# A change to a kernel

A Trainium2 kernel in Tile. Each change is traced through the code before it is run; then its result is given, and at the end why.

## The inputs

From the reference program:

~~~python
D_MODEL = 1024
BATCH = 1
SEQ = 256
DEPTH = 1
N_META = 16
DN_HEADS = 4
DN_HEAD_DIM = 128
DN_WIDTH = DN_HEADS * DN_HEAD_DIM
DN_CONV = 4
DN_CHUNK = 64
SB_HEADS = 8
SB_HEAD_DIM = 64
SB_WIDTH = SB_HEADS * SB_HEAD_DIM
SB_BLOCK = 128
N_BRANCH = 2
IN_COLS = 4 * DN_WIDTH + 2 * DN_HEADS + 3 * SB_WIDTH + N_BRANCH * D_MODEL
SPLIT_POINTS = [3 * DN_WIDTH, 4 * DN_WIDTH, 4 * DN_WIDTH + DN_HEADS, 4 * DN_WIDTH + 2 * DN_HEADS,
                4 * DN_WIDTH + 2 * DN_HEADS + 3 * SB_WIDTH]
COL_DN_V0 = 2 * DN_WIDTH
COL_SB_V0 = 4 * DN_WIDTH + 2 * DN_HEADS + 2 * SB_WIDTH
N_GROUPS = 4
EXPERTS_PER_GROUP = 8
TOP_K_IN_GROUP = 2
EXPERT_FF = 256
DEEPNORM_ALPHA = (2.0 * DEPTH) ** 0.25
DEEPNORM_BETA = (8.0 * DEPTH) ** -0.25
LN_EPS = 1e-5
RMS_EPS = 1e-6
DEPTH_2 = 2
N_MIXERS = 3
N_HEADS = 8
HEAD_DIM = D_MODEL // N_HEADS
ROT_DIM = HEAD_DIM // 4
ROPE_THETA = 500000.0
MOBA_BLOCK = 256
MOBA_TOPK = 3
Q_CHUNK = 16
POOL_WINDOWS = (2, 4, 8, 16)
CONV_WIDTH = 3
def setup_inputs(seed=0):
    out = dict(first_inputs(seed))
    for name, value in second_inputs(seed + 1).items():
        if name != "x":
            out[name + "_2"] = value
    return out
def setup_inputs(seed=0):
    import zlib
    import numpy as np
    out = dict(_drawn_inputs(seed))
    spreads = {}
    factors = {'b_gate': 8.0,
     'dn_norm_g': 7.009,
     'router_group_b': 8.0,
     'router_expert_b': 8.0,
     'norm_mix_2': 4.647,
     'norm_final_2': 22.976,
     'norm_mlp_2': 7.479,
     'pool_scale_2': 8.0}
    for name, (base, spread) in spreads.items():
        noise = np.random.default_rng([zlib.crc32(name.encode()), seed]).standard_normal(out[name].shape)
        drawn = base * np.exp(spread * noise) if base else spread * noise
        out[name] = __import__('jax').numpy.asarray(drawn.astype(out[name].dtype))
    for name, factor in factors.items():
        out[name] = (out[name] * factor).astype(out[name].dtype)
    return out
~~~

## The kernel

This version passes the check below. Parts that the changes do not touch are left out, as marked.

~~~python
from contextlib import ExitStack
import numpy as np
import concourse.bass as bass
import concourse.tile as tile
from concourse import mybir
from concourse.bass import ds
from concourse._compat import with_exitstack
F32 = mybir.dt.float32
F32R = mybir.dt.float32r
I32 = mybir.dt.int32
AF = mybir.ActivationFunctionType
OP = mybir.AluOpType
AX = mybir.AxisListType
PSUM = bass.MemoryType.PSUM
D = 1024
SEQ = 256
META = 16
T = META + SEQ
H = 4
# ... lines 20 to 30 stand in the diff
WINDOWS = (2, 4, 8, 16)
def _consts():
    p = np.arange(128)
    i = p[None, :]
    j = p[:, None]
    parts = {}
    parts["ident"] = np.eye(128)
    parts["ones"] = np.ones((128, 128))
    parts["strict"] = np.where(i > j, 1.0, 0.0)
    tri = np.where(i <= j, 0.0, NEG)
    parts["causal"] = np.concatenate([tri, np.zeros((128, 128)), tri], axis=1)
    parts["iota"] = np.broadcast_to(np.arange(32.0) - 1000.0, (128, 32))
    parts["iota8"] = np.broadcast_to(np.arange(8.0), (128, 8))
    parts["rev4"] = np.broadcast_to(4.0 - np.arange(4.0), (128, 4))
    parts["eid"] = np.broadcast_to(np.concatenate([np.arange(32) // 4, np.arange(32) % 4]).astype(float), (128, 64))
    fr = np.float32(500000.0) ** (-np.arange(0, 32, 2, dtype=np.float32) / np.float32(32.0))
    parts["freq"] = np.broadcast_to(fr[None].astype(np.float32), (128, 16))
# ... lines 48 to 69 left out
    parts["hmask"] = (np.arange(4)[None, :] == j // 32).astype(float)
    off, o = {}, 0
    for n, a in parts.items():
        off[n] = (o, a.shape[1])
        o += a.shape[1]
    arr = np.concatenate([np.asarray(a, np.float32) for a in parts.values()], axis=1)
    return np.ascontiguousarray(arr), off
_CARR, _COFF = _consts()
_NPERM = _COFF["nincl"][0]
def _pool_matrix():
    t = np.arange(SEQ)
    m = np.zeros((128, 4, 272), np.float32)
    for g, w in enumerate(WINDOWS):
        cnt = np.minimum(t + 1, w).astype(np.float32)
        inside = (t[:, None] <= t[None, :]) & (t[:, None] > t[None, :] - w)
        f = np.where(inside, np.float32(1.0) / cnt[None, :], 0.0) - np.eye(SEQ)
# ... lines 86 to 98 left out
_VCOLS = {}
# ... lines 100 to 116 left out
def host_arrays(inp):
# ... lines 118 to 123 left out
    dnh = np.zeros((128, 2), np.float32)
# ... lines 125 to 135 left out
    a["pos"] = np.ascontiguousarray(f["positions_2"].reshape(2, 128).T)
# ... lines 137 to 158 left out
    ab = np.zeros((1024, 36), np.float32)
# ... lines 160 to 167 left out
    wexp = np.empty((8, 12, 128, 4, 512), np.float32)
    wexp[:, :8, :, :, :256] = gt.transpose(0, 2, 3, 1, 4)
    wexp[:, :8, :, :, 256:] = up.transpose(0, 2, 3, 1, 4)
    dn = f["expert_w_down"][0].reshape(8, 4, 2, 128, 2, 512)
    wexp[:, 8:] = dn.transpose(0, 4, 2, 3, 1, 5).reshape(8, 4, 128, 4, 512)
    a["wexp"] = wexp
# ... lines 174 to 179 left out
        return np.concatenate(o, axis=0)
    pw = f["pool_w_2"][0].reshape(4, 2, 128, 2, 128).transpose(2, 0, 3, 1, 4).reshape(1, 128, 2048)
    qkv = xst(f["attn_w_qkv_2"][0]).reshape(6, 2, 128, 2048)[[0, 2, 1, 3, 4, 5]].reshape(12, 128, 2048)
    a["poolm"] = _pool_matrix()
    post = [qkv, pair(wst(f["attn_w_o_2"][0]), 2), mlp(f["mlp_w_up_2"][0], f["mlp_w_down_2"][0]),
            pw, mlp(f["mlp_w_up_2"][1], f["mlp_w_down_2"][1])]
    a["wpost"] = np.ascontiguousarray(np.concatenate(post, axis=0))
    return a
@with_exitstack
def tile_hybrid_block(ctx: ExitStack, tc: tile.TileContext, A, out, dump=None, stop=99):
    nc = tc.nc
    V, S, G, PE = nc.vector, nc.scalar, nc.gpsimd, nc.tensor
    dump = dump or (lambda *a: None)
    perm = ctx.enter_context(tc.tile_pool(name="perm", bufs=1))
# ... lines 194 to 199 stand in the diff
    wsm = perm.tile([128, 576], F32, name="wsm")
    def C(n, p=slice(0, 128)):
        o, w = _COFF[n]
        return cst[p, o:o + w] if o < _NPERM else cpre[p, o - _NPERM:o - _NPERM + w]
    def col(n, i):
        o, _ = _VCOLS[n]
        return colv[:, o + i:o + i + 1]
    def row(n, pool, tag="row"):
        o, w = _ROWS[n]
        t = pool.tile([128, w], F32, tag=tag, name="row_" + n)
        src = A["rowv"]
        nc.sync.dma_start(t, bass.AP(tensor=src.tensor, offset=src.offset + o, ap=[[0, 128], [1, w]]))
        return t
# ... lines 213 to 216 left out
    def split_into(hi, lo, src, sub=None):
        S.copy(hi, src)
        (sub or V).tensor_tensor(lo, src, hi.bitcast(F32), op=OP.subtract)
    class Stream:
        def __init__(self, dram, n_chunks):
            self.dram, self.i, self.n, self.raw, self.q, self.got = dram, 0, n_chunks, [], [], 0
        def load(self, n):
            while self.got < min(n, self.n):
                self.raw.append(load_chunk(self.dram, self.got))
                self.got += 1
        def split(self):
            i, q = divmod(self.i, 2)
            self.i += 1
            if q == 0:
# ... lines 231 to 237 stand in the diff
        def ahead(self):
            while self.i < 2 * self.n and len(self.q) < 2:
                self.split()
        def half(self):
            self.ahead()
            return self.q.pop(0)
    def ws_half(stream, m0, nk, xh, xl, width, fn, newbank):
        wh, wl = stream.half()
        for q in range(8 // nk):
            p = newbank()
            for k in range(nk):
                o = (q * nk + k) * 128
                PE.matmul(p[:, :width], wh[:, o:o + 128], xh[:, k, :], start=k == 0, stop=False)
# ... lines 251 to 265 left out
    def rsqrt(x, shape):
# ... lines 267 to 270 left out
        ti = small.tile([128, n], I32, tag=f"rs_i{n}", name="rs_i")[:P]
        V.tensor_scalar(ti, x.bitcast(I32), 1, None, op0=OP.arith_shift_right)
        V.tensor_scalar(y.bitcast(I32), ti, -1.0, float(0x5F1FFFF9), op0=OP.mult, op1=OP.add)
        V.tensor_tensor(t, y, y, op=OP.mult)
        V.tensor_tensor(t, t, x, op=OP.mult)
        V.scalar_tensor_tensor(z, t, -RS_A, y, op0=OP.add, op1=OP.mult)
        V.tensor_tensor(t, z, z, op=OP.mult)
        V.tensor_tensor(t, t, x, op=OP.mult)
        V.tensor_scalar(y, t, RS_Q[0], RS_Q[1], op0=OP.mult, op1=OP.add)
        V.tensor_tensor(y, y, t, op=OP.mult)
        V.scalar_tensor_tensor(y, y, RS_Q[2], z, op0=OP.add, op1=OP.mult)
        return y
    def rsqrt1(x):
        P = x.shape[0]
        ti = small.tile([128, 1], I32, tag="r1_i", name="r1_i", bufs=4)[:P]
        y, z, t = [small.tile([128, 1], F32, tag=f"r1_{k}", name="r1", bufs=4)[:P] for k in "yzt"]
        V.tensor_scalar(ti, x.bitcast(I32), 1, None, op0=OP.arith_shift_right)
        V.tensor_scalar(y.bitcast(I32), ti, -1.0, float(0x5F1FFFF9), op0=OP.mult, op1=OP.add)
        V.scalar_tensor_tensor(t, y, x, y, op0=OP.mult, op1=OP.mult)
        V.scalar_tensor_tensor(z, t, -RS_A, y, op0=OP.add, op1=OP.mult)
        V.scalar_tensor_tensor(t, z, x, z, op0=OP.mult, op1=OP.mult)
        V.tensor_scalar(y, t, RS_Q[0], RS_Q[1], op0=OP.mult, op1=OP.add)
        V.tensor_tensor(y, y, t, op=OP.mult)
        V.scalar_tensor_tensor(y, y, RS_Q[2], z, op0=OP.add, op1=OP.mult)
# ... lines 295 to 307 left out
    px = ctx.enter_context(ExitStack())
    pre = px.enter_context(tc.tile_pool(name="pre", bufs=1))
    ps = ctx.enter_context(tc.tile_pool(name="ps", bufs=8, space=PSUM))
    mixx = px.enter_context(ExitStack())
    mix = mixx.enter_context(tc.tile_pool(name="mix", bufs=1, side="right"))
# ... lines 313 to 315 left out
    nc.sync.dma_start(m_sb, A["meta"])
    for c in range(2):
        nc.sync.dma_start(h0[:, c, :], A["x"][c * 128:(c + 1) * 128, :])
    nc.sync.dma_start(colv, A["colv"])
    nc.sync.dma_start(cst, A["cst"][:, :_NPERM])
    wpre = Stream(A["wpre"], len(PRE_ORDER) // 2)
    wpre.load(1)
    nc.sync.dma_start(wsm, A["wsm"])
    wpre.load(2)
    cpre = pre.tile([128, _CARR.shape[1] - _NPERM], F32, name="cpre")
    nc.sync.dma_start(cpre, A["cst"][:, _NPERM:])
    wpre.load(3)
    gdn = row("dn_norm_g", pre, "gdn")
    eb = pre.tile([128, 2, D], F32, tag="g1", name="eb")
    for q in range(2):
        src = A["rowv"]
        nc.sync.dma_start(eb[:, q, :], bass.AP(tensor=src.tensor, offset=src.offset + q * D, ap=[[0, 128], [1, D]]))
    ident = C("ident")
    hh = pre.tile([128, 8, T], F32R, tag="hh", name="hh")
    hl = pre.tile([128, 8, T], F32R, tag="hl", name="hl")
    pk = [bank("pk") for _ in range(8)]
    for src, a, n in ((m_sb, 0, 16), (h0[:, 0, :], 16, 128), (h0[:, 1, :], 144, 128)):
        mu, r = ln_stats(src)
        V.tensor_scalar(src, src, mu, r, op0=OP.subtract, op1=OP.mult)
        for k in range(8):
            PE.transpose(pk[k][:, a:a + n], src[:, k * 128:(k + 1) * 128], ident[:n, :n])
# ... lines 342 to 351 left out
    for c in range(2):
        for q in range(2):
            G.tensor_tensor(h0[:, c, :], h0[:, c, :], eb[:, q, :], op=OP.add if q else OP.mult)
# ... lines 355 to 360 left out
    cv = lambda m: (cq, kT, cvv)[m // 4][:, m % 4, :]
    def dn_evac(m, p):
# ... lines 363 to 367 left out
        S.activation(cv(m), ac, AF.Tanh)
        V.scalar_tensor_tensor(cv(m), cv(m), 1.0, ac, op0=OP.add, op1=OP.mult)
# ... lines 370 to 392 left out
    def invert(At, n, levels, nm):
# ... lines 394 to 397 left out
        bc = lambda m: C(m)[:, None, :].to_broadcast([128, n, 128])
        t0 = mix.tile([128, W], F32, tag=f"inv_t{n}", name="inv_t", bufs=2)
        G.tensor_tensor(w3(t0), w3(At), bc("lev1"), op=OP.mult)
# ... lines 401 to 406 left out
        for s in levels:
            last = s == levels[-1]
            Bt = mix.tile([128, W], F32, tag=f"inv_t{n}", name="inv_b", bufs=2)
            G.tensor_tensor(w3(Bt), w3(At), bc(f"lev{s}"), op=OP.mult)
# ... lines 411 to 427 left out
    def delta():
# ... lines 429 to 450 left out
        for i, (a, b) in enumerate(CH):
            p = bank()
            prow.append(p)
            for h in range(4):
                PE.transpose(p[:b - a, HS[h]], kT[:, h, a:b], ident)
            for h in range(4):
                S.activation(junk(b - a), p[:b - a, HS[h]], AF.Square, accum_out=ssk[:b - a, i * 4 + h:i * 4 + h + 1])
# ... lines 458 to 460 left out
        for i, (a, b) in enumerate(CH):
# ... lines 462 to 480 left out
        G.memset(zz, 0.0)
        for q in (0, 32, 96):
            qs = slice(q, q + 4)
            V.tensor_tensor(zz[qs].rearrange("p (h c) -> p h c", c=32)[:, :, :16],
                            C("zmask")[qs].rearrange("p (h c) -> p h c", c=32)[:, :, :16],
                            st[qs, None, 0:16].to_broadcast([4, 4, 16]), op=OP.mult)
        pz = bank()
        PE.matmul(pz[:, 0:128], C("sel3")[:, 1:2].to_broadcast([128, 128]), zz, start=True, stop=True)
        PE.matmul(pz[:, 128:131], zz, C("sel3"), start=True, stop=True)
# ... lines 490 to 492 left out
        V.scalar_tensor_tensor(dm, pz[:, 0:128], mcol[:, 1:2], C("nincl_m"), op0=OP.subtract, op1=OP.add)
        S.activation(dm, dm, AF.Exp)
        V.tensor_tensor(dm, dm, C("strict_m"), op=OP.mult)
        yield
        mk = mix.tile([128, 128], F32, name="mk")
        G.memset(mk, 0.0)
        G.tensor_copy(mk.rearrange("p (h c) -> p h c", c=32)[:, :, :16], kT[:, :, :16])
        edl = mix.tile([128, 2, 4], F32, name="edl")
        di = {}
        for c in range(2):
# ... lines 503 to 509 left out
            for h in range(4):
                V.scalar_tensor_tensor(di[c][:, HS[h]], pd[:, HS[h]], pc[c][:, 32 + h:33 + h], C("nincl"),
# ... lines 512 to 520 left out
        for c in range(2):
            a = META + c * 128
            ds_ = mix.tile([128, 512], F32, tag="inv_u4", name="dstr", bufs=2)
            G.tensor_tensor(v3(ds_), v3(di[c]), C("strict")[:, None, :].to_broadcast([128, 4, 128]), op=OP.mult)
# ... lines 525 to 531 left out
            gens.append(invert(At, 4, (2, 4, 8, 16, 32, 64), f"{c}"))
# ... lines 533 to 542 left out
        for h in range(4):
            sq = mix.tile([128, T], F32, tag="cacc", name="sq", bufs=3)
            S.activation(sq, cq[:, h, :], AF.Square)
            for c in range(2):
                PE.matmul(pn[:, c * 4 + h:c * 4 + h + 1], sq[:, META + c * 128:META + c * 128 + 128],
                          C("ones")[:, 0:1], start=True, stop=True)
        V.tensor_scalar(rq, pn[:, :8], 1e-6, None, op0=OP.add)
        rq = rsqrt(rq, (128, 8))
        V.tensor_scalar(rq, rq, float(128.0 ** -0.5), None, op0=OP.mult)
        yield
        mv_ = mix.tile([128, 128], F32, name="mvt")
        G.memset(mv_, 0.0)
        G.tensor_copy(mv_.rearrange("p (h c) -> p h c", c=32)[:, :, :16], cvv[:, :, :16])
# ... lines 556 to 569 left out
        while live:
# ... lines 571 to 581 left out
        V.tensor_tensor(v3(vb), vd[:, None, :].to_broadcast([128, 4, 128]),
                        C("hmask")[:, :, None].to_broadcast([128, 4, 128]), op=OP.mult)
# ... lines 584 to 590 left out
        for c in range(2):
# ... lines 592 to 627 left out
            for h in range(4):
                S.activation(junk(128), oraw[:, c, HS[h]], AF.Square, accum_out=ss[:, h:h + 1])
# ... lines 630 to 638 left out
        ofin.append(oraw)
    ofin = []
    def stick(j, sb):
        vrow = mix.tile([128, 3, 128], F32, tag="sbv", name="sbv", bufs=2)
        p = bank()
        for i, (a, b) in enumerate(CH):
# ... lines 645 to 654 left out
        for h in range(2):
            V.scalar_tensor_tensor(zs[:, h, :], zz_[h][:, :416], 0.125, C("sbmask"), op0=OP.mult, op1=OP.add)
        S.activation(e, zs, AF.Abs)
        S.activation(e, e, AF.Exp, scale=-1.0)
        S.activation(e, e, AF.Ln, bias=1.0)
        yield
        V.scalar_tensor_tensor(e, zs, 0.0, e, op0=OP.max, op1=OP.add)
# ... lines 662 to 665 left out
        G.tensor_tensor(zs, zs, e, op=OP.subtract)
# ... lines 667 to 672 left out
        for h in range(2):
            pt = bank()
            for i, a in enumerate((16, 160, 288)):
                PE.transpose(pt[:, HS[i]], zs[:, h, a:a + 128], ident)
            for i, a in enumerate((0, 144)):
# ... lines 678 to 690 left out
    def fill():
        sb = None
        pz2 = [None, None]
        for kind, m in FILL:
            if kind == "sb":
# ... lines 696 to 698 left out
                if m % 3 == 2:
                    sticks.append(stick(m // 3, sb))
            elif kind == "z":
# ... lines 702 to 704 left out
                if m == 3:
                    for c in range(2):
# ... lines 707 to 709 left out
                        G.tensor_tensor(v3(zr[:, c, :]), v3(zr[:, c, :]), gdn[:, None, :].to_broadcast([128, 4, 128]),
# ... lines 711 to 718 left out
    for n, m in enumerate(DN_ORDER):
# ... lines 720 to 722 left out
        if n in DN_STEPS:
            next(M)
    m_on = f_on = True
    while m_on or f_on or sticks:
# ... lines 727 to 730 left out
        if sticks and next(sticks[0], "end") == "end":
            sticks.pop(0)
    oraw = ofin[0]
    for c in range(2):
        V.tensor_tensor(oraw[:, c, :], oraw[:, c, :], zr[:, c, :], op=OP.mult)
        p = bank()
        for h in range(4):
            PE.transpose(p[:, HS[h]], oraw[:, c, HS[h]], ident)
        split_into(odh[:, :, c * 128:(c + 1) * 128], odl[:, :, c * 128:(c + 1) * 128], v3(p))
    mixx.close()
    rowp = ctx.enter_context(tc.tile_pool(name="rowp", bufs=2, side="right", reuse_waits="tile"))
    r2x = ctx.enter_context(ExitStack())
    ring2 = r2x.enter_context(tc.tile_pool(name="ring2", bufs=N_RING2, side="right", reuse_waits="tile"))
    exq = []
# ... lines 745 to 760 stand in the diff
    def sb_evac(m, p):
        V.scalar_tensor_tensor(gT(8 + m), gT(8 + m), 1.0, p[:, :SEQ], op0=OP.add, op1=OP.mult)
    def dn_merge(m, p):
        V.scalar_tensor_tensor(gT(m), gT(m), 1.0, p[:, :SEQ], op0=OP.add, op1=OP.mult)
        G.tensor_tensor(gT(m), gT(m), gT(8 + m), op=OP.add)
        S.activation(mh[:, m, :], gT(m), AF.Copy, scale=0.5)
        V.scalar_tensor_tensor(ml[:, m, :], gT(m), 0.5, mh[:, m, :].bitcast(F32), op0=OP.mult, op1=OP.subtract)
    wpre.ahead()
    for i in range(4):
        prefetch(i // 2)
        ws_half(wpre, 2 * i, 4, osh, osl, SEQ, sb_evac, bank)
    for i in range(4):
        prefetch(2 + i // 2)
        ws_half(wpre, 2 * i, 4, odh, odl, SEQ, dn_merge, bank)
    pw = {}
    for n in range(2):
        pw[n] = [bank(), bank()]
        for k0 in range(0, 8, 2):
            prefetch(4 + n * 4 + k0 // 2)
# ... lines 780 to 786 left out
    def accs():
        return [[bank("acc") for _ in range(2)] for _ in range(2)]
    evac_i = [0]
    def evac(dst, src):
        evac_i[0] += 1
        if evac_i[0] % 2:
            S.copy(dst, src)
        else:
            V.tensor_copy(dst, src)
    def transposed(src, newbank=bank2):
        ps4 = [newbank() for _ in range(4)]
        for c in range(2):
            for k in range(8):
                PE.transpose(ps4[k // 2][:, (k % 2) * 256 + c * 128:(k % 2) * 256 + c * 128 + 128],
                             src[:, c, k * 128:(k + 1) * 128], ident)
        return [ps4[k // 2][:, (k % 2) * 256:(k % 2 + 1) * 256] for k in range(8)]
    def normalise(src, before):
        for c in range(2):
            before(c)
            mu, r = ln_stats(src[:, c, :])
            if c == 0:
                V.tensor_scalar(src[:, c, :], src[:, c, :], mu, r, op0=OP.subtract, op1=OP.mult)
            else:
                nm = small.tile([128, 1], F32, tag="nm", name="nm")
                V.scalar_tensor_tensor(nm, mu, -1.0, r, op0=OP.mult, op1=OP.mult)
                S.activation(src[:, c, :], src[:, c, :], AF.Identity, bias=nm, scale=r)
    def affine(i, dst, src, g, b):
        if i % 2:
            V.tensor_scalar(dst, src, g, b, op0=OP.mult, op1=OP.add)
        else:
            S.activation(dst, src, AF.Identity, bias=b, scale=g)
    mx = ctx.enter_context(ExitStack())
    ring3[0] = mx.enter_context(tc.tile_pool(name="ring3", bufs=N_RING3, reuse_waits="tile"))
    moe = mx.enter_context(tc.tile_pool(name="moe", bufs=1, reuse_waits="tile"))
    rb = row("rb", moe, "rb")
# ... lines 822 to 828 left out
    lT = moe.tile([36, SEQ], F32, name="lT")
# ... lines 830 to 833 left out
    L = moe.tile([128, 2, 36], F32, name="L")
    V.tensor_tensor(L, pl2[:, :72].rearrange("p (c n) -> p c n", n=36),
                    rb[:, None, :].to_broadcast([128, 2, 36]), op=OP.add)
    def rt(shape, name, dt=F32, **kw):
        return moe.tile([128] + shape, dt, name=name, **kw)
    def tt(o, a, b, op):
        V.tensor_tensor(o, a, b, op=op)
    gm = rt([2, 1], "gm")
    V.tensor_reduce(gm, L[:, :, 0:4], axis=AX.X, op=OP.max)
    gd = rt([2, 4], "gd")
    tt(gd, L[:, :, 0:4], gm.to_broadcast([128, 2, 4]), OP.subtract)
    goh = rt([2, 4], "goh")
    V.scalar_tensor_tensor(goh, gd, -(2.0 ** -25), C("rev4")[:, None, :].to_broadcast([128, 2, 4]),
                           op0=OP.is_ge, op1=OP.mult)
    gm2 = rt([2, 1], "gm2")
    V.tensor_reduce(gm2, goh, axis=AX.X, op=OP.max)
    tt(goh, goh, gm2.to_broadcast([128, 2, 4]), OP.is_equal)
    g48 = goh[:, :, :, None].to_broadcast([128, 2, 4, 8])
    sl_ = rt([2, 4, 8], "sl")
    tt(sl_, L[:, :, 4:36].rearrange("p c (g e) -> p c g e", e=8), g48, OP.mult)
    sel = rt([2, 8], "sel")
    V.tensor_reduce(sel, sl_.rearrange("p c g e -> p c e g"), axis=AX.X, op=OP.add)
    top = rt([2, 8], "top")
    tix = rt([2, 8], "tix", mybir.dt.uint32)
# ... lines 858 to 861 left out
    tf = rt([2, 2, 1], "tf")
    V.tensor_copy(tf[:, :, :, 0], tix[:, :, 0:2])
    oh = rt([2, 2, 8], "oh")
    for c in range(2):
        tt(oh[:, c], C("iota8")[:, None, :].to_broadcast([128, 2, 8]), tf[:, c].to_broadcast([128, 2, 8]), OP.is_equal)
    m8 = rt([2, 8], "m8")
    tt(m8, oh[:, :, 0, :], oh[:, :, 1, :], OP.add)
    msk = rt([2, 4, 8], "msk")
# ... lines 870 to 872 left out
    PE.matmul(pr[:, 0:64], C("strict"), msk_, start=True, stop=False)
    PE.matmul(pr[:, 32:64], C("ones"), msk_[:, 0:32], start=False, stop=True)
    rk = rt([2, 32], "rk")
    V.scalar_tensor_tensor(rk.rearrange("p c e -> p (c e)"), msk_, -1000.0, pr[:, :64], op0=OP.mult, op1=OP.add)
    def one_hot(g):
        t = moe.tile([128, 2, 128], F32, tag="G", name="G", bufs=2)
        tt(t.rearrange("p c (e j) -> p c e j", j=CAP), C("iota")[:, None, None, :].to_broadcast([128, 2, 4, CAP]),
           rk[:, :, g * 4:(g + 1) * 4, None].to_broadcast([128, 2, 4, CAP]), OP.is_equal)
# ... lines 881 to 883 left out
    PE.matmul(pc_[:, 0:32], C("ones"), msk_[:, 0:32], start=True, stop=False)
    PE.matmul(pc_[:, 0:32], C("ones"), msk_[:, 32:64], start=False, stop=True)
    ge_ = rt([2, 4], "ge")
    S.activation(ge_, gd, AF.Exp)
    gs = rt([2, 1], "gs")
    V.tensor_reduce(gs, ge_, axis=AX.X, op=OP.add)
    w2 = rt([2, 2, 1], "w2")
    tt(w2[:, :, 1, :], top[:, :, 1:2], top[:, :, 0:1], OP.subtract)
    S.activation(w2[:, :, 1, :], w2[:, :, 1, :], AF.Exp)
    wd = rt([2, 1], "wd")
# ... lines 894 to 899 left out
    cmb = rt([2, 4, 8], "cmb")
    tt(cmb, m8[:, :, None, :].to_broadcast([128, 2, 4, 8]), g48, OP.mult)
    cmb_ = cmb.rearrange("p c g e -> p c (g e)")
    cnt = rt([32], "cnt")
    nb = rt([32], "nb")
    ci = rt([32], "ci")
    cx = rt([32], "cx")
    ctr = rt([1], "ctr")
    n_ext = moe.tile([1, 1], I32, name="n_ext")
    def count_blocks():
        V.tensor_copy(cnt, pc_[:, 0:32])
        V.tensor_scalar(nb, cnt, float(CAP), None, op0=OP.is_gt)
        for m_ in range(2, SEQ // CAP):
# ... lines 913 to 951 stand in the diff
        for k0 in range(0, 8, 4):
            p = bank2()
            for k in range(k0, k0 + 4):
                for c in range(2):
                    PE.matmul(p[:, (k - k0) * 128:(k - k0 + 1) * 128], h0[:, c, k * 128:(k + 1) * 128], Gt[:, c, :],
                              start=c == 0, stop=c == 1)
            for k in range(k0, k0 + 4):
                affine(k, xt[:, k, :], p[:, (k - k0) * 128:(k - k0 + 1) * 128], col("ln1g", k), col("ln1b", k))
        return xt
# ... lines 961 to 968 stand in the diff
        off = rt([32], "xoff")
        V.tensor_scalar(off, cx, ctr, float(CAP), op0=OP.subtract, op1=OP.mult)
        V.tensor_scalar(off, off, float(-CAP), None, op0=OP.add)
        jk = rt([32], "xjk")
        who = rt([2], "xwho")
        for q in range(2):
            V.scalar_tensor_tensor(jk, act, 1.0, C("eid")[:, q * 32:(q + 1) * 32], op0=OP.mult, op1=OP.mult,
                                   accum_out=who[:, q:q + 1])
        whoi = moe.tile([1, 2], I32, name="xwhoi")
# ... lines 978 to 992 stand in the diff
            V.scalar_tensor_tensor(jk, act, 1.0, cmb_[:, c, :], op0=OP.mult, op1=OP.mult, accum_out=s1[:, c, 1:2])
            V.tensor_scalar(gx[:, c, :], C("iota"), s1[:, c, 0:1], None, op0=OP.is_equal)
            V.tensor_scalar(gxc[:, c, :], gx[:, c, :], s1[:, c, 1:2], None, op0=OP.mult)
        px_ = bank2()
        for k in range(8):
# ... lines 998 to 1012 stand in the diff
                w = weights(k // 2)
            PE.matmul(pg[:CAP, :], xx[:, k, :], w[:, (k % 2) * 512:(k % 2 + 1) * 512], start=k == 0, stop=k == 7)
        hid = moe.tile([128, 256], F32, tag="hid", name="xhid", bufs=2)[:CAP]
        S.activation(hid, pg[:CAP, :256], AF.Silu)
        V.tensor_tensor(hid, hid, pg[:CAP, 256:], op=OP.mult)
        pt = bank2()
        for q in range(2):
            PE.transpose(pt[:, q * CAP:(q + 1) * CAP], hid[:, q * 128:(q + 1) * 128], ident[:CAP, :CAP])
        hT = rt([2, CAP], "xhT")
        S.copy(hT.rearrange("p q s -> p (q s)"), pt[:, :2 * CAP])
        for n in range(2):
            ys = moe.tile([128, 512], F32, tag="ys", name="xys", bufs=2)[:CAP]
            w = weights(4 + n)
            py = bank2()
            for q in range(2):
                PE.matmul(py[:CAP, :], hT[:, q, :], w[:, q * 512:(q + 1) * 512], start=q == 0, stop=q == 1)
            S.copy(ys, py[:CAP, :])
# ... lines 1030 to 1035 stand in the diff
        for c in range(2):
            for a in pend:
                scatter(*a, c)
        pend.clear()
# ... lines 1040 to 1049 stand in the diff
        tt(gc.rearrange("p c (e j) -> p c e j", j=CAP), Gt.rearrange("p c (e j) -> p c e j", j=CAP),
           cmb.rearrange("p c g e -> p c (g e)")[:, :, g * 4:(g + 1) * 4, None].to_broadcast([128, 2, 4, CAP]), OP.mult)
        if g + 1 < NG:
            Gt = one_hot(g + 1)
        pg = bank2()
        for k in range(8):
            w = exq.pop(0).rearrange("p (e n) -> p e n", n=512)
            for e in range(4):
                PE.matmul(pg[32 * e:32 * e + 32, :], xt[:, k, 32 * e:32 * e + 32], w[:, e, :], start=k == 0, stop=k == 7)
            prefetch(n_slots)
            if k == 2:
                pP = bank2()
                for c in range(2):
                    PE.transpose(pP[:, c * 128:(c + 1) * 128], gc[:, c, :], ident)
                Pm = moe.tile([128, SEQ], F32, tag="Pm", name="Pm", bufs=2)
                evac(Pm, pP[:, :SEQ])
            if k == 4:
                if ya is None:
                    ya = accs()
                flush()
        hid = moe.tile([128, 256], F32, tag="hid", name="hid", bufs=2)
# ... lines 1071 to 1077 left out
        hT = moe.tile([128, 2, 128], F32, tag="hT", name="hT", bufs=2)
        evac(hT, pt[:, :256].rearrange("p (q s) -> p q s", s=128))
        for n in range(2):
            py = bank2()
            for i in range(2):
                w = exq.pop(0).rearrange("p (e n) -> p e n", n=512)
                for e in range(4):
                    PE.matmul(py[32 * e:32 * e + 32, :], hT[:, i, 32 * e:32 * e + 32], w[:, e, :],
                              start=i == 0, stop=i == 1)
                prefetch(n_slots)
            ys = moe.tile([128, 512], F32, tag="ys", name="ys", bufs=2)
            evac(ys, py)
            pend.append((g, n, Pm, ys))
        if g == NG - 2:
            g1 = row("ln1_g", rowp)
            b1 = row("ln1_b", rowp)
            for c in range(2):
                for t, op in ((g1, OP.mult), (b1, OP.add)):
                    G.tensor_tensor(h0[:, c, :], h0[:, c, :], t, op=op)
    flush()
    def added(c):
        for n in range(2):
            sl = (slice(None), c, slice(n * 512, n * 512 + 512))
            V.scalar_tensor_tensor(h0[sl], h0[sl], ALPHA, ya[c][n], op0=OP.mult, op1=OP.add)
    normalise(h0, added)
# ... lines 1103 to 1108 stand in the diff
        V.scalar_tensor_tensor(xl[:, k, :], x[:, k, :], col(gname, k), xh[:, k, :].bitcast(F32),
                               op0=OP.mult, op1=OP.subtract)
    def parts():
        return (post.tile([128, 8, SEQ], F32R, tag="xh", name="xh"), post.tile([128, 8, SEQ], F32R, tag="xl", name="xl"))
    x = post.tile([128, 8, SEQ], F32, name="x")
    xh, xl = parts()
    pk = transposed(h0)
    for k in range(8):
        affine(k, x[:, k, :], pk[k], col("ln2g", k), col("ln2b", k))
        scaled(x, k, "nmix0", xh, xl)
# ... lines 1119 to 1137 stand in the diff
    atx = ctx.enter_context(ExitStack())
    at = atx.enter_context(tc.tile_pool(name="at", bufs=1, reuse_waits="tile"))
    qkT = [at.tile([128, 8, SEQ], F32, name=n) for n in ("qT", "kTT")]
    vv = at.tile([128, 2, D], F32, name="vv")
    oh_ = at.tile([128, 8, SEQ], F32R, name="oh")
    ol_ = at.tile([128, 8, SEQ], F32R, name="ol")
    SC = float(1.0 / np.sqrt(128.0))
    rs = [None, None]
    def rope_rows(n, pb):
        out_ = []
        for c in range(2):
            r = at.tile([128, 4, 128], F32, tag="qrow", name="qrow", bufs=4)
            S.activation(r.rearrange("p h d -> p (h d)"), pb[c], AF.Copy, scale=rs[c])
            sn = trig[:, 0, c, None, :].to_broadcast([128, 4, 16])
            cs = trig[:, 1, c, None, :].to_broadcast([128, 4, 16])
            t4 = at.tile([128, 4, 4, 16], F32, tag="rot", name="rot", bufs=2)
            x1, x2 = r[:, :, 0:16], r[:, :, 16:32]
            for i_, (u_, v_) in enumerate(((x1, cs), (x2, sn), (x2, cs), (x1, sn))):
# ... lines 1156 to 1158 left out
            out_.append(r)
# ... lines 1160 to 1168 left out
    def scores(h):
# ... lines 1170 to 1173 left out
        V.tensor_tensor(sc, p[:, :384], C("causal"), op=OP.add)
# ... lines 1175 to 1181 left out
        V.tensor_scalar(sc[:, 0:128], sc[:, 0:128], mx_[:, 2:3], None, op0=OP.mult)
        V.tensor_scalar(sc[:, 128:384], sc[:, 128:384], mx_[:, 3:4], None, op0=OP.mult)
        scs[h] = sc
    pts = {}
    def probs(h):
        p = bank4()
        for i_ in range(3):
            PE.transpose(p[:, HS[i_]], scs[h][:, HS[i_]], ident)
        pts[h] = at.tile([128, 384], F32, tag="pT", name="pT", bufs=3)
        evac(pts[h], p[:, :384])
    def values(h):
        hs_ = slice(h * 128, h * 128 + 128)
        po = bank4()
# ... lines 1195 to 1202 stand in the diff
        pb = [bank2(), bank2()]
        for k0 in range(0, 8, 2):
            xs_half(wpost, k0, 8, xh, xl, pb)
            if n == 0 and k0 == 4:
                rs[:] = rstd_columns(acc, bank4)
            if k0 == 2:
                for f in later:
                    f()
                later = []
            if n == 4 and k0 >= 4:
                scores(k0 // 2 - 2)
            if n == 5:
                scores(2 + k0 // 2)
                probs(k0 // 2)
        if n < 4:
            later.append(rope_rows(n, pb))
        else:
            for c in range(2):
                S.activation(vv[:, c, (n - 4) * 512:(n - 3) * 512], pb[c], AF.Copy, scale=rs[c])
    scores(6)
    values(0)
    scores(7)
    values(1)
    for h in range(4, 8):
        probs(h)
        values(h - 2)
    values(6)
    values(7)
    def residual(gname, xh, xl, acc):
# ... lines 1232 to 1241 stand in the diff
    atx.close()
    dump("x1", x)
    if stop <= 3:
        return
    def mlp(xh, xl, acc, after):
        ac = [bank4("acc") for _ in range(4)]
        hb, r2 = {}, []
        def up(g):
            hh_ = post.tile([128, 4, SEQ], F32R, tag="mh", name="mhh", bufs=2)
            hl_ = post.tile([128, 4, SEQ], F32R, tag="ml", name="mhl", bufs=2)
            hb[g] = (hh_, hl_)
            def fn(m, p):
                t = post.tile([128, SEQ], F32, tag="relu", name="relu", bufs=3)
                S.activation(t, p[:, :SEQ], AF.Relu)
                V.tensor_tensor(t, t, t, op=OP.mult)
                split_into(hh_[:, m, :], hl_[:, m, :], t)
            for m in range(4):
                ws_half(wpost, m, 8, xh, xl, SEQ, fn, bank2)
        def tile_of(m, g, k, wh, wl, first, last):
            hh_, hl_ = hb[g]
            ms = slice(m * 128, m * 128 + 128)
            o = ac[m // 2][:, (m % 2) * 256:(m % 2 + 1) * 256]
            PE.matmul(o, wh[:, ms], hh_[:, k, :], start=first, stop=False)
            PE.matmul(o, wl[:, ms], hh_[:, k, :], start=False, stop=False)
# ... lines 1266 to 1272 stand in the diff
            r2.append(t)
        up(0)
        for g in range(8):
            if g < 7:
                up(g + 1)
            if g == 0:
                scale()
            if g < 7:
                for k in range(4):
                    wh, wl = wpost.half()
                    for m in range(8):
                        tile_of(m, g, k, wh, wl, g == 0 and k == 0 and m % 2 == 0, False)
                continue
            for k in range(0, 4, 2):
                ws = [wpost.half(), wpost.half()]
                for m in range(8):
                    for j in range(2):
                        tile_of(m, g, k + j, *ws[j], False, k + j == 3 and m % 2 == 1)
                    if k == 2 and m % 2:
                        t = post.tile([128, 2, SEQ], F32, tag="scaled", name="scaled", bufs=2)
# ... lines 1293 to 1301 stand in the diff
        return
    plx = ctx.enter_context(ExitStack())
    pl_ = plx.enter_context(tc.tile_pool(name="pool", bufs=1, reuse_waits="tile"))
    pmat = pl_.tile([128, 4, 272], F32, name="pmat")
    nc.sync.dma_start(pmat.rearrange("p g t -> p (g t)"), A["poolm"])
    ph = pl_.tile([128, 8, SEQ], F32R, name="ph")
    plo = pl_.tile([128, 8, SEQ], F32R, name="plo")
    rows = pl_.tile([128, 2, D], F32, name="rows")
    pr4 = []
    for kq in range(2):
        for c in range(2):
            p = bank2()
            for k in range(4):
                PE.transpose(p[:, HS[k]], x[:, kq * 4 + k, c * 128:(c + 1) * 128], ident)
            pr4.append((kq, c, p))
    rs = rstd_columns(acc2, bank4)
# ... lines 1318 to 1321 left out
            V.tensor_scalar(rows[:, c, kq * 512:(kq + 1) * 512], p, rs[c], None, op0=OP.mult)
    for g in range(4):
        p = bank2()
        for k in range(2):
            ks = slice((2 * g + k) * 128, (2 * g + k + 1) * 128)
            o = p[:, k * 256:(k + 1) * 256]
            PE.matmul(o[:, 128:256], rows[:, 1, ks], pmat[:, g, 144:272], start=True, stop=False)
            PE.matmul(o[:, 128:144], rows[:, 0, ks], pmat[:, g, 128:144], start=False, stop=True)
            PE.matmul(o[:, 0:128], rows[:, 0, ks], pmat[:, g, 0:128], start=True, stop=True)
        for k in range(2):
            kk = 2 * g + k
            pk_ = p[:, k * 256:(k + 1) * 256]
            S.activation(ph[:, kk, :], pk_, AF.Copy, scale=col("nmix1", kk))
# ... lines 1335 to 1341 stand in the diff
            m = 4 * q + j
            p = bank4()
            for k in range(2):
                ws_ = slice((j * 2 + k) * 128, (j * 2 + k + 1) * 128)
                kk = m // 2 * 2 + k
                PE.matmul(p[:, :SEQ], wh[:, ws_], ph[:, kk, :], start=k == 0, stop=False)
                PE.matmul(p[:, :SEQ], wl[:, ws_], ph[:, kk, :], start=False, stop=False)
# ... lines 1349 to 1359 stand in the diff
        if m % 4 == 3:
            for c in range(2):
                p = bank2()
                for k in range(4):
                    PE.transpose(p[:, HS[k]], x[:, m - 3 + k, c * 128:(c + 1) * 128], ident)
                pend[c].append(p)
    mlp(xh, xl, acc, last)
    dump("x4", x)
    rs = rstd_columns(acc2, bank4)
    for c in range(2):
        o = post.tile([128, D], F32, tag="ofin", name="ofin", bufs=2)
        for n in range(2):
            ns = slice(n * 512, n * 512 + 512)
# ... lines 1373 to 1388 left out
~~~

## The check

Each version is built for the chip and then run in the instruction-level simulator with its race detector on. The run must end, and the outputs must be finite and agree with the reference within bounds. A version can fail by a data race, a semaphore race, a deadlock, NaN or inf, wrong values, a read of memory that it has not written, or a refusal by the build. The simulator fills memory that was never written with NaN and refuses most reads of bytes that still belong to an earlier tile. Tile gives a tile its slot at its first write; tiles of one tag take their slots in the order in which the code first writes them, while other ready work may be reordered; a deadlock over slots is found when the kernel is built.

## Change 1, to the kernel above

~~~diff
--- before.py
+++ after.py
@@ -20,11 +20,12 @@
 SBH = 8
 NG = 8
 CAP = 32
-LOOP_AT = 3
+SPARE_AT = 2
+LOOP_AT = 5
 N_RING = 3
 N_RING2 = 10
 N_RING3 = 4
-DN_STEPS = (2, 4, 5, 6, 7, 8, 9, 10)
+DN_STEPS = (2, 4, 7, 8, 9, 10, 11)
 ALPHA = float(np.float32(2.0 ** 0.25))
 NEG = -1e30
 BIG = 1e30
@@ -194,6 +195,7 @@
     small = ctx.enter_context(tc.tile_pool(name="small", bufs=2))
     ring = ctx.enter_context(tc.tile_pool(name="ring", bufs=N_RING))
     cvt = ctx.enter_context(tc.tile_pool(name="cvt", bufs=2))
+    cvp = [cvt]
     act1 = ctx.enter_context(tc.tile_pool(name="act1", bufs=1))
     cst = perm.tile([128, _NPERM], F32, name="cst")
     colv = perm.tile([128, _NV], F32, name="colv")
@@ -231,7 +233,7 @@
                 self.load(i + N_RING)
                 self.cur = self.raw.pop(0)
             s = slice(q * 1024, q * 1024 + 1024)
-            w = cvt.tile([128, 2048], F32R, tag="cv", name="wsplit")
+            w = cvp[0].tile([128, 2048], F32R, tag="cv", name="wsplit")
             wh, wl = w[:, :1024], w[:, 1024:]
             split_into(wh, wl, self.cur[:, s])
             self.q.append((wh, wl))
@@ -745,16 +747,20 @@
     exn = [0]
     n_slots = N_RING2 + N_RING + 2 + N_RING3
     def prefetch(n):
-        while len(exq) < n and exn[0] < 96:
+        while len(exq) < n and exn[0] < 99:
             i = exn[0]
             exn[0] += 1
             j = i % n_slots
             pool, tag = ((ring2, "w") if j < N_RING2 else (ring, "w") if j < N_RING2 + N_RING else
                          (cvt, "cv") if j < N_RING2 + N_RING + 2 else (ring3[0], "w"))
             t = pool.tile([128, 2048], F32, tag=tag, name="wexp")
-            last_load[0] = nc.sync.dma_start(t, A["wexp"][i // 12, i % 12].rearrange("p e n -> p (e n)"))
+            if 0 <= i - 12 * SPARE_AT < 3:
+                last_load[0] = spare_load[0](t, i - 12 * SPARE_AT)
+            else:
+                g, k = divmod(i if i < 12 * SPARE_AT else i - 3, 12)
+                last_load[0] = nc.sync.dma_start(t, A["wexp"][g, k].rearrange("p e n -> p (e n)"))
             exq.append(t)
-    last_load = [None]
+    last_load, spare_load = [None], [None]
     ring3 = [None]
     mh = pre.tile([128, 8, SEQ], F32R, tag="hh", name="mh")
     ml = pre.tile([128, 8, SEQ], F32R, tag="hl", name="ml")
@@ -913,39 +919,8 @@
             V.scalar_tensor_tensor(nb, cnt, float(CAP * m_), nb, op0=OP.is_gt, op1=OP.add)
         V.tensor_tensor_scan(ci, nb, nb, 0.0, op0=OP.add, op1=OP.bypass)
         tt(cx, ci, nb, OP.subtract)
-        V.tensor_copy(n_ext, ci[0:1, 31:32])
+        V.tensor_scalar(n_ext, ci[0:1, 31:32], -1.0, 0.0, op0=OP.add, op1=OP.max)
         V.memset(ctr, 0.0)
-    pos_i = perm.tile([128, 2], I32, name="pos_i")
-    nc.sync.dma_start(pos_i, A["pos"])
-    pos = perm.tile([128, 2], F32, name="pos")
-    V.tensor_copy(pos, pos_i)
-    ang = perm.tile([128, 2, 2, 16], F32, name="ang")
-    for c in range(2):
-        V.tensor_scalar(ang[:, 0, c, :], C("freq"), pos[:, c:c + 1], None, op0=OP.mult)
-    TWO_PI = 2.0 * np.pi
-    parts_, rest = [], TWO_PI
-    for bits in (8, 8, 8):
-        e_ = np.floor(np.log2(rest))
-        q_ = np.floor(rest / 2.0 ** (e_ - bits + 1)) * 2.0 ** (e_ - bits + 1)
-        parts_.append(float(q_))
-        rest -= q_
-    parts_.append(float(np.float32(rest)))
-    a0 = ang[:, 0].rearrange("p c f -> p (c f)")
-    a1 = ang[:, 1].rearrange("p c f -> p (c f)")
-    ki = perm.tile([128, 32], I32, name="ki")
-    kf = perm.tile([128, 32], F32, name="kf")
-    V.tensor_scalar(ki, a0, float(1.0 / TWO_PI), None, op0=OP.mult)
-    V.tensor_copy(kf, ki)
-    for q_ in parts_:
-        V.scalar_tensor_tensor(a0, kf, -q_, a0, op0=OP.mult, op1=OP.add)
-    PI = float(np.nextafter(np.float32(np.pi), np.float32(0)))
-    V.tensor_scalar(a1, a0, float(np.pi / 2), None, op0=OP.add)
-    V.tensor_scalar(kf, a1, PI, -TWO_PI, op0=OP.is_gt, op1=OP.mult)
-    V.tensor_tensor(a1, a1, kf, op=OP.add)
-    angf = ang.rearrange("p a c f -> p (a c f)")
-    V.tensor_scalar(angf, angf, PI, -PI, op0=OP.min, op1=OP.max)
-    trig = perm.tile([128, 2, 2, 16], F32, name="trig")
-    S.activation(trig.rearrange("p a c f -> p (a c f)"), angf, AF.Sin)
     prefetch(n_slots)
     def gather(g, Gt):
         xt = moe.tile([128, 8, 128], F32, tag="xt", name="xt", bufs=2)
@@ -961,8 +936,39 @@
     xt = gather(0, G0)
     count_blocks()
     ya = None
+    pos_i = moe.tile([128, 2], I32, name="pos_i")
+    nc.sync.dma_start(pos_i, A["pos"])
+    pos = moe.tile([128, 2], F32, name="pos")
+    V.tensor_copy(pos, pos_i)
+    ang = moe.tile([128, 2, 2, 16], F32, name="ang")
+    for c in range(2):
+        V.tensor_scalar(ang[:, 0, c, :], C("freq"), pos[:, c:c + 1], None, op0=OP.mult)
+    TWO_PI = 2.0 * np.pi
+    parts_, rest = [], TWO_PI
+    for bits in (8, 8, 8):
+        e_ = np.floor(np.log2(rest))
+        q_ = np.floor(rest / 2.0 ** (e_ - bits + 1)) * 2.0 ** (e_ - bits + 1)
+        parts_.append(float(q_))
+        rest -= q_
+    parts_.append(float(np.float32(rest)))
+    a0 = ang[:, 0].rearrange("p c f -> p (c f)")
+    a1 = ang[:, 1].rearrange("p c f -> p (c f)")
+    ki = moe.tile([128, 32], I32, name="ki")
+    kf = moe.tile([128, 32], F32, name="kf")
+    V.tensor_scalar(ki, a0, float(1.0 / TWO_PI), None, op0=OP.mult)
+    V.tensor_copy(kf, ki)
+    for q_ in parts_:
+        V.scalar_tensor_tensor(a0, kf, -q_, a0, op0=OP.mult, op1=OP.add)
+    PI = float(np.nextafter(np.float32(np.pi), np.float32(0)))
+    V.tensor_scalar(a1, a0, float(np.pi / 2), None, op0=OP.add)
+    V.tensor_scalar(kf, a1, PI, -TWO_PI, op0=OP.is_gt, op1=OP.mult)
+    V.tensor_tensor(a1, a1, kf, op=OP.add)
+    angf = ang.rearrange("p a c f -> p (a c f)")
+    V.tensor_scalar(angf, angf, PI, -PI, op0=OP.min, op1=OP.max)
+    trig = perm.tile([128, 2, 2, 16], F32, name="trig")
+    S.activation(trig.rearrange("p a c f -> p (a c f)"), angf, AF.Sin)
     lg, lb = _VCOLS["ln1g"][0], _VCOLS["ln1b"][0]
-    def overflow():
+    def who_is_next():
         act = rt([32], "xact")
         V.tensor_scalar(act, cx, ctr, None, op0=OP.is_le)
         V.scalar_tensor_tensor(act, ci, ctr, act, op0=OP.is_gt, op1=OP.mult)
@@ -978,15 +984,16 @@
         V.tensor_copy(whoi, who[0:1, :])
         eg = nc.values_load(whoi[0:1, 0:1], engines=[mybir.EngineType.SP], min_val=0, max_val=7)
         ej = nc.values_load(whoi[0:1, 1:2], engines=[mybir.EngineType.SP], min_val=0, max_val=3)
-        def weights(i):
-            t = rowp.tile([128, 1024], F32, tag="row", name="wx")
-            src = A["wexp"][ds(eg, 1), 2 * i:2 * i + 2, :, ds(ej, 1), :]
-            nc.sync.dma_start(t.rearrange("p (k n) -> p k n", n=512), src.rearrange("a k p b n -> p (a k) (b n)"))
-            return t
+        return act, off, eg, ej
+    def spare_weights(t, eg, ej, i, n):
+        src = A["wexp"][ds(eg, 1), i:i + n, :, ds(ej, 1), :]
+        return nc.sync.dma_start(t.rearrange("p (k n) -> p k n", n=512), src.rearrange("a k p b n -> p (a k) (b n)"))
+    def spare_tokens(act, off):
         gx = rt([2, CAP], "xG")
         gxc = rt([2, CAP], "xGc")
         sv = rt([2, 32], "xsv")
         s1 = rt([2, 2], "xs1")
+        jk = rt([32], "xjk2")
         for c in range(2):
             tt(sv[:, c, :], rk[:, c, :], off, OP.add)
             V.scalar_tensor_tensor(jk, act, 1.0, sv[:, c, :], op0=OP.mult, op1=OP.mult, accum_out=s1[:, c, 0:1])
@@ -998,15 +1005,17 @@
             for c in range(2):
                 PE.matmul(px_[:, k * CAP:(k + 1) * CAP], h0[:, c, k * 128:(k + 1) * 128], gx[:, c, :],
                           start=c == 0, stop=c == 1)
-        xx = moe.tile([128, 8, CAP], F32, tag="hT", name="xx", bufs=2)
+        xx = rt([8, CAP], "xx")
         V.tensor_tensor(xx, px_[:, :8 * CAP].rearrange("p (k s) -> p k s", s=CAP),
                         colv[:, lg:lg + 8, None].to_broadcast([128, 8, CAP]), op=OP.mult)
         V.tensor_tensor(xx, xx, colv[:, lb:lb + 8, None].to_broadcast([128, 8, CAP]), op=OP.add)
         pp = bank2()
         for c in range(2):
             PE.transpose(pp[:CAP, c * 128:(c + 1) * 128], gxc[:, c, :], ident)
-        pm = moe.tile([128, SEQ], F32, tag="Pm", name="xpm", bufs=2)[:CAP]
+        pm = moe.tile([CAP, SEQ], F32, name="xpm")
         V.tensor_copy(pm, pp[:CAP, :SEQ])
+        return xx, pm
+    def spare_block(xx, pm, weights):
         pg = bank2()
         for k in range(8):
             if k % 2 == 0:
@@ -1030,6 +1039,16 @@
             for c in range(2):
                 PE.matmul(ya[c][n], pm[:, c * 128:(c + 1) * 128], ys, start=False, stop=False)
         V.tensor_scalar(ctr, ctr, 1.0, None, op0=OP.add)
+    def overflow():
+        act, off, eg, ej = who_is_next()
+        xx, pm = spare_tokens(act, off)
+        def weights(i):
+            t = rowp.tile([128, 1024], F32, tag="row", name="wx")
+            spare_weights(t, eg, ej, 2 * i, 2)
+            return t
+        spare_block(xx, pm, weights)
+    act, off, eg, ej = who_is_next()
+    spare_load[0] = lambda t, j: spare_weights(t, eg, ej, 4 * j, 4)
     def scatter(g, n, Pm, ys, c):
         PE.matmul(ya[c][n], Pm[:, c * 128:(c + 1) * 128], ys, start=g == 0, stop=g == NG - 1)
     def flush():
@@ -1040,10 +1059,16 @@
     pend = []
     Gt = G0
     for g in range(NG):
+        if g == SPARE_AT - 1:
+            spare = spare_tokens(act, off)
+        if g == SPARE_AT:
+            wsp = [exq.pop(0) for _ in range(3)]
+            spare_block(*spare, lambda i: wsp[i // 2][:, (i % 2) * 1024:(i % 2 + 1) * 1024])
+            prefetch(n_slots)
         if g == LOOP_AT:
             flush()
             with tc.issue_after(last_load[0].ins):
-                n_x = nc.values_load(n_ext[0:1, 0:1], min_val=0, max_val=15)
+                n_x = nc.values_load(n_ext[0:1, 0:1], min_val=0, max_val=14)
             with tc.For_i(0, n_x, 1):
                 overflow()
         gc = moe.tile([128, 2, 128], F32, tag="gc", name="gc")
@@ -1103,6 +1128,7 @@
     mx.close()
     r2x.close()
     post = ctx.enter_context(tc.tile_pool(name="post", bufs=1, reuse_waits="tile"))
+    cvp[0] = ctx.enter_context(tc.tile_pool(name="cv4", bufs=4, reuse_waits="tile"))
     wpost = Stream(A["wpost"], 81)
     def scaled(x, k, gname, xh, xl):
         S.activation(xh[:, k, :], x[:, k, :], AF.Copy, scale=col(gname, k))
@@ -1119,19 +1145,24 @@
     dump("h2", x)
     if stop <= 2:
         return
-    def mean_square(x, k, acc):
-        sq = post.tile([128, SEQ], F32, tag="sq", name="sq", bufs=2)
-        S.activation(sq, x[:, k, :], AF.Square)
-        if k == 0:
-            G.tensor_copy(acc, sq)
+    def mean_square(x, m, acc):
+        sq = post.tile([128, 2, SEQ], F32, tag="sq", name="sq", bufs=2)
+        S.activation(sq, x[:, m - 1:m + 1, :], AF.Square)
+        if not acc:
+            acc.append(sq)
+        elif m < 7:
+            t = post.tile([128, 2, SEQ], F32, tag="acc", name="acc", bufs=2)
+            G.tensor_tensor(t, acc[0], sq, op=OP.add)
+            acc[0] = t
         else:
-            G.tensor_tensor(acc, acc, sq, op=OP.add)
-    def sum_tile():
-        return post.tile([128, SEQ], F32, tag="acc", name="acc", bufs=2)
+            acc.append(sq)
     def rstd_columns(acc, newbank):
         p = newbank()
         for c in range(2):
-            PE.matmul(p[:, c:c + 1], acc[:, c * 128:(c + 1) * 128], C("ones")[:, 0:1], start=True, stop=True)
+            for i, a in enumerate(acc):
+                for j in range(2):
+                    PE.matmul(p[:, c:c + 1], a[:, j, c * 128:(c + 1) * 128], C("ones")[:, 0:1],
+                              start=i == j == 0, stop=i == j == 1)
         t = small.tile([128, 2], F32, tag="ms", name="ms")
         V.tensor_scalar(t, p[:, :2], 1.0 / D, 1e-6, op0=OP.mult, op1=OP.add)
         return [rsqrt1(t[:, c:c + 1]) for c in range(2)]
@@ -1195,8 +1226,8 @@
         PE.matmul(po[:, 0:256], vv[:, 0, hs_], pts[h][:, 0:256], start=True, stop=False)
         PE.matmul(po[:, 128:256], vv[:, 1, hs_], pts[h][:, 256:384], start=False, stop=True)
         split_into(oh_[:, h, :], ol_[:, h, :], po[:, :256])
-    acc = sum_tile()
-    for k in range(8):
+    acc = []
+    for k in range(1, 8, 2):
         mean_square(x, k, acc)
     later = []
     for n in range(6):
@@ -1232,10 +1263,11 @@
         def fn(m, p):
             V.tensor_tensor(x[:, m, :], x[:, m, :], p[:, :SEQ], op=OP.add)
             scaled(x, m, gname, xh, xl)
-            mean_square(x, m, acc)
+            if m % 2:
+                mean_square(x, m, acc)
         return fn
     xh, xl = parts()
-    acc = sum_tile()
+    acc = []
     fn = residual("nmlp0", xh, xl, acc)
     for i in range(8):
         ws_half(wpost, i, 8, oh_, ol_, SEQ, fn, bank2)
@@ -1266,7 +1298,9 @@
             PE.matmul(o, wh[:, ms], hl_[:, k, :], start=False, stop=last)
         def scale():
             p = bank2()
-            PE.matmul(p[:, :SEQ], C("ones"), acc, start=True, stop=True)
+            for i, a in enumerate(acc):
+                for j in range(2):
+                    PE.matmul(p[:, :SEQ], C("ones"), a[:, j, :], start=i == j == 0, stop=i == j == 1)
             t = post.tile([128, SEQ], F32, tag="r2", name="r2")
             V.tensor_scalar(t, p[:, :SEQ], 1.0 / D, 1e-6, op0=OP.mult, op1=OP.add)
             V.reciprocal(t, t)
@@ -1293,9 +1327,8 @@
                         V.tensor_tensor(t, ac[m // 2].rearrange("p (a t) -> p a t", a=2),
                                         r2[0][:, None, :].to_broadcast([128, 2, SEQ]), op=OP.mult)
                         V.tensor_tensor(x[:, m - 1:m + 1, :], x[:, m - 1:m + 1, :], t, op=OP.add)
-                        after(m - 1)
                         after(m)
-    acc2 = sum_tile()
+    acc2 = []
     mlp(xh, xl, acc, lambda m: mean_square(x, m, acc2))
     dump("x2", x)
     if stop <= 4:
@@ -1335,7 +1368,7 @@
             V.scalar_tensor_tensor(plo[:, kk, :], pk_, col("nmix1", kk), ph[:, kk, :].bitcast(F32),
                                    op0=OP.mult, op1=OP.subtract)
     xh, xl = parts()
-    acc = sum_tile()
+    acc = []
     for q in range(2):
         wh, wl = wpost.half()
         for j in range(4):
@@ -1349,11 +1382,12 @@
                 PE.matmul(p[:, :SEQ], wh[:, ws_], plo[:, kk, :], start=False, stop=k == 1)
             V.scalar_tensor_tensor(x[:, m, :], p[:, :SEQ], col("pscale", m), x[:, m, :], op0=OP.mult, op1=OP.add)
             scaled(x, m, "nmlp1", xh, xl)
-            mean_square(x, m, acc)
+            if m % 2:
+                mean_square(x, m, acc)
     plx.close()
     dump("x3", x)
     nf = row("norm_final", rowp)
-    acc2 = sum_tile()
+    acc2 = []
     pend = [[], []]
     def last(m):
         mean_square(x, m, acc2)
~~~

### Trace

1. Hunks in order.
 - Constants: `SPARE_AT = 2`, `LOOP_AT` 3→5, `DN_STEPS` 8→7 entries.
 - `cvp = [cvt]`, and the stream split takes tag "cv" from `cvp[0]`.
 - `prefetch`: 99 entries, with 24..26 loaded by `spare_load[0]`.
 - `n_ext` becomes max(total−1, 0). The rotary angles move from `perm` to `moe`; `trig` stays in `perm`.
 - `overflow` is split into `who_is_next`, `spare_weights`, `spare_tokens` and `spare_block`; `xx` and `xpm` get their own tiles.
 - Main loop: `spare_tokens` at g=1 and `spare_block` at g=2. The dynamic loop moves to g=5 with max 14.
 - New pool `cv4` of 4 × 8 KiB.
 - `mean_square` works on column pairs and keeps a list `acc`; readers and callers follow.

2. `DN_STEPS` and `cvp`. `M` is advanced one time fewer inside the loop, and `while m_on or f_on or sticks` drains what remains. Parts of the body of `M` are left out. `cvp[0]` is `cvt` until the post phase, so early splits are unchanged.

3. Is `spare_load[0]` set before entry 24? `n_slots` = 10+3+2+4 = 19. The `prefetch(n_slots)` before `gather` takes `exn` to 19 at most. `spare_load[0] = lambda ...` comes before the g loop. In g=0 the 12 pops let `exn` reach 31, so entries 24..26 load there. Entry 23 gives divmod(23,12) = (1,11), entry 27 gives divmod(24,12) = (2,0), and entry 98 gives divmod(95,12) = (7,11). Two groups pop 24 entries, so `wsp` is exactly 24..26. Indices close.

4. Spare weight layout. Tile j takes chunks 4j..4j+3 as 4×512 columns. The old `weights(i)` was chunks 2i, 2i+1; the new slice `wsp[i // 2][:, (i % 2) * 1024...]` is the same pair for i=0..5. `eg` and `ej` are SP registers, and the loads issue on `nc.sync`. This closes.

5. Count and the empty case. With total 0, `ci > 0` is nowhere true, so `act` is zero and `s1` is zero. `iota` runs −1000..−969 and never equals 0, so `gx`, `gxc` and `pm` are zero and the block adds finite zeros. With total N, the spare does block 0 and raises `ctr` to 1, and the loop does N−1. There are 512 assignments and CAP is 32, so N ≤ 15 and max 14 holds. `n_ext` is written in `count_blocks`, before its `values_load`.

6. Are the `ya` banks open when the spare accumulates with `start=False`? `ya = accs()` runs in g=0 at k=4. In g=1 at k=4, `flush()` scatters group 0 with `start=g == 0`. The spare at g=2 follows that, so its adds land on started sums; `stop=True` comes only at g=7. Accumulation is sound.

7. Tiles written by `spare_block` at g=2. `hid` (tag "hid", 2 slots): g=1's `hid` has been consumed by its transposes. `xhT` is its own tag. `xx` and `xpm` were given their own tags. What remains is `ys = moe.tile([128, 512], F32, tag="ys", name="xys", bufs=2)[:CAP]`, sharing two slots with the main loop.

8. Who holds the two "ys" slots at that point?
 - g=0 ends: `pend.append((g, n, Pm, ys))` twice; slots A and B are held by group 0.
 - g=1, k=4: `flush()` scatters group 0 and clears `pend`; A and B are released.
 - g=1 ends: n=0 writes A, n=1 writes B; `pend` holds both. Their only readers are the scatters of the next `flush()`.
 - g=2 begins: the `if g == SPARE_AT` block pops `wsp`, calls `spare_block` and prefetches. It contains no `flush()`. The next one is at g=2, k=4, later in the code.
 So the spare's first `S.copy(ys, py[:CAP, :])` needs slot A or slot B; the release of A waits on the group 1, n=0 scatters, and that of B on the group 1, n=1 scatters.

9. Can those scatters be moved earlier to free a slot, since other ready work may be reordered? `scatter` is `PE.matmul(ya[c][n], Pm..., ys, ...)`. The spare issues `PE.matmul(ya[c][n], pm..., ys, start=False, stop=False)` earlier in the code, on the same `ya[c][0]`. Both write the same accumulator, and Tile tracks write-after-write, so the scatter stays behind the spare matmul. For n=0 the cycle is:
 - the spare matmul on `ya[c][0]` needs `xys` written;
 - `xys` needs slot A or slot B;
 - slot A needs scatter (1, 0) on `ya[c][0]`, and slot B needs scatter (1, 1) on `ya[c][1]`;
 - scatter (1, 0) needs the spare matmul on `ya[c][0]`, and scatter (1, 1) likewise the one on `ya[c][1]`, which reads the second `xys`, first written after this one.
 The Trainium skill's PSUM page says matmul writes land in issue order, so the engine itself offers no way round this chain.

10. Does the dynamic loop suffer alike? At `LOOP_AT` the code calls `flush()` before the loop, so `pend` is empty and both slots have had their readers. The cycle belongs to the spare call alone, and it does not depend on how many tokens overflow, because `spare_block` runs unconditionally.

11. `mean_square`. m=1 stores sq in slot 0; m=3 adds slot 1 into acc slot 0; m=5 adds sq slot 0 into acc slot 1; m=7 appends sq slot 1. `acc` is then two tiles [128, 2, 256]. `rstd_columns` makes four matmuls per column, start on the first and stop on the last; `scale` does the same at width 256. Each list is read before the next one's m=3 needs the held sq slot. `after(m)` is called at odd m only, and both x columns are written by then. This closes.

12. Space in the attention phase. `post`: x, xh, xl 24 KiB, mh/ml 16, relu 3, scaled 4, ofin 8, sq 4, acc 4, r2 1, making 64. `at`: 40 for five full tiles, qrow 8, rot 2, pT 4.5, and one `sc` 1.5, making 56. ring 24, cvt 16, cv4 32, rowp 8, h0 8, and about 6.5 of visible `perm`. In bytes: 65536 + 57344 + 24576 + 16384 + 32768 + 8192 + 8192 + 6656 = 219648, against about 212992 usable by the Trainium skill's SBUF size table. That counts the tags listed for their pool's whole life. If space is taken per live tile, `ofin`, mh and the rest come after `atx.close()` and it fits. Several tile lines are left out, so this remains a possible second build failure.

13. Weighing. The slot cycle of steps 8 and 9 rests wholly on printed lines and holds on every schedule; the space total rests on how pools are charged and on unseen lines. The forecast is that the build stops on a deadlock over the "ys" slots at g=2, with a space refusal as the lesser possibility.

Verdict before the run: it deadlocks (chance of passing: 6 in 100).

### Result

The version was refused by the build.

~~~text
ValueError: Not enough space for pool "at" with 62.15625 kb per partition, max_allocated=0 in MemoryType.SB. There was 47.09375 kb per partition left
  Pool allocated at kernel.py:1170
  line 1420, in kernel: tile_hybrid_block(tc, aps, out)
~~~

## Trying a fix

Step 12 named this as its lesser risk: pool "at" needs 62.15625, 47.09375 are left, 15.0625 KiB short beside the 32 KiB of `cv4`. Halving `cv4` suffices if `cvt` supplies two buffers. Steps 7 to 9 found the "ys" cycle, still unrun; a `flush()` cures it.

~~~diff
--- before.py
+++ after.py
@@ -234,5 +234,5 @@
                 self.cur = self.raw.pop(0)
             s = slice(q * 1024, q * 1024 + 1024)
-            w = cvp[0].tile([128, 2048], F32R, tag="cv", name="wsplit")
+            w = cvp[self.i % len(cvp)].tile([128, 2048], F32R, tag="cv", name="wsplit")
             wh, wl = w[:, :1024], w[:, 1024:]
             split_into(wh, wl, self.cur[:, s])
@@ -1063,4 +1063,5 @@
             spare = spare_tokens(act, off)
         if g == SPARE_AT:
+            flush()
             wsp = [exq.pop(0) for _ in range(3)]
             spare_block(*spare, lambda i: wsp[i // 2][:, (i % 2) * 1024:(i % 2 + 1) * 1024])
@@ -1129,5 +1130,5 @@
     r2x.close()
     post = ctx.enter_context(tc.tile_pool(name="post", bufs=1, reuse_waits="tile"))
-    cvp[0] = ctx.enter_context(tc.tile_pool(name="cv4", bufs=4, reuse_waits="tile"))
+    cvp.append(ctx.enter_context(tc.tile_pool(name="cv4", bufs=2, reuse_waits="tile")))
     wpost = Stream(A["wpost"], 81)
     def scaled(x, k, gname, xh, xl):
~~~

`cv4` falls to 16 KiB, so 63.09375 KiB remain against 62.15625, a margin of 0.9375. Alternating `cvt` and `cv4` keeps four split buffers in round-robin order. The early `flush()` issues group 1's scatters before the spare writes "ys", and the later `flush()` finds `pend` empty. Space should close; the remaining risk is an unprinted dependency or a fault first seen in scheduling. Chance of passing: 80 in 100.

The patched version passed the check.

The run confirms that the halved `cv4`, alternated with `cvt`, ends the space refusal; the patched version was not run on a chip. It cures the fault for the check. No run tested `flush()` alone, so "a `flush()` cures it" is not proven. The patch gives up two of the change's four new slots and the later place of group 1's scatters; a separate tag for `xys`, if space allows, is another place to mend.

## Why change 1 failed

The rule comes from the message: a pool must fit in what is left per partition, and it is charged as a whole, not tile by tile. Before the change the stream's splits reused the two slots of `cvt`, no second conversion pool was open, and the square and sum tiles were half as wide; that left the room "at" needs. The wider tiles take only 4 KiB more, and the patch keeps them; the shortage of 15.0625 KiB comes from the 32 KiB of `cv4`, opened while `cvt` stays open.

On a chip. The build refuses this version, so no program exists and nothing reaches a chip.

The trace in hindsight. The forecast of a deadlock was not what the build reported; it refused the version for lack of SBUF space, which step 13 had ranked as the lesser possibility. Step 12 reached the shortage and then let it go. It summed 219648 bytes against about 212992, then wrote "If space is taken per live tile, `ofin`, mh and the rest come after `atx.close()` and it fits." That charging was assumed, while the message gives "at" one figure for the whole pool. Its figure of 56 KiB for "at" was also too low.

Step 2 is right that "early splits are unchanged", and step 12 did count `cvt` beside `cv4`; the fault lay in setting that total aside.

Steps 8 and 9 describe a cycle over tag "ys". No run shows it: the failing build stopped on space, and whether it would have met the cycle with enough space was not run. The patched version has `flush()` before `spare_block`, which empties `pend` there, so it does not have that cycle. Its pass neither confirms nor denies that the cycle would have stopped the build.

To carry over. When a change opens a new pool or widens a pool's tiles, add up every pool open at each later allocation made while that pool stays open, charging each one all its tags times `bufs`, and let a total over the limit decide the forecast.
